# A change to a kernel

A Trainium2 kernel in raw Bass. Each change is traced through the code before it is run; then its result is given, and at the end why.

## The inputs

From the reference program:

~~~python
D_MODEL = 1024
BATCH = 1
SEQ = 512
DEPTH = 2
GRID_W = 64
CTX_LEN = 256
EPS = 1e-6
ROPE_BASE = 10000.0
QBLK = 128
GQA_HEADS = 4
GQA_KV_HEADS = 2
GQA_GROUP = GQA_HEADS // GQA_KV_HEADS
GQA_DIM = 64
NA_HEADS = 4
NA_DIM = 64
NA_WIN_ROWS = 8
NA_WIN_COLS = 16
DIFF_HEADS = 4
DIFF_QK_DIM = 32
DIFF_V_DIM = 64
MLA_HEADS = 4
MLA_NOPE = 64
MLA_ROPE = 32
MLA_V = 64
MLA_Q_LORA = 192
MLA_KV_LORA = 128
MIX_WIDTH = GQA_HEADS * GQA_DIM + NA_HEADS * NA_DIM + DIFF_HEADS * DIFF_V_DIM + MLA_HEADS * MLA_V
IN_SPLITS = (
    GQA_HEADS * GQA_DIM, GQA_KV_HEADS * GQA_DIM, GQA_KV_HEADS * GQA_DIM,
    NA_HEADS * NA_DIM, NA_HEADS * NA_DIM, NA_HEADS * NA_DIM,
    DIFF_HEADS * 2 * DIFF_QK_DIM, DIFF_HEADS * 2 * DIFF_QK_DIM, DIFF_HEADS * DIFF_V_DIM,
    MLA_Q_LORA, MLA_KV_LORA, MLA_ROPE,
)
IN_COLS = sum(IN_SPLITS)
N_EXPERTS = 16
MOE_GROUPS = 4
EXPERTS_PER_GROUP = N_EXPERTS // MOE_GROUPS
MOE_TOPK_GROUPS = 1
MOE_TOPK = 2
D_EXPERT = 256
D_SHARED = 256
~~~

The reference program's inputs, by name, type and shape:

~~~text
x: float32 [1, 512, 1024]
c: float32 [1, 1024]
ctx: float32 [1, 256, 1024]
c_ctx: float32 [1024]
w_mod: float32 [2, 1024, 6144]
b_mod: float32 [2, 6144]
norm_mix: float32 [2, 1024]
norm_ffn: float32 [2, 1024]
w_in: float32 [2, 1024, 2400]
w_out: float32 [2, 1024, 1024]
gqa_q_norm: float32 [2, 64]
gqa_k_norm: float32 [2, 64]
na_rel_bias: float32 [2, 4, 15, 31]
diff_lq1: float32 [2, 32]
diff_lk1: float32 [2, 32]
diff_lq2: float32 [2, 32]
diff_lk2: float32 [2, 32]
diff_subln: float32 [2, 64]
mla_q_norm: float32 [2, 192]
mla_w_q_up: float32 [2, 192, 384]
mla_kv_norm: float32 [2, 128]
mla_w_kv_up: float32 [2, 128, 512]
router_w: float32 [1024, 16]
router_b: float32 [16]
moe_w_gate: float32 [2, 16, 1024, 256]
moe_w_up: float32 [2, 16, 1024, 256]
moe_w_down: float32 [2, 16, 256, 1024]
shared_w_gate: float32 [2, 1024, 256]
shared_w_up: float32 [2, 1024, 256]
shared_w_down: float32 [2, 256, 1024]
final_norm: float32 [1024]
~~~

## The kernel

This version passes the check below. Parts that the changes do not touch are left out, as marked.

~~~python
import math
from contextlib import ExitStack
import numpy as np
import concourse.bass as bass
from concourse import mybir
ALU = mybir.AluOpType
ACT = mybir.ActivationFunctionType
AX = mybir.AxisListType
F32 = mybir.dt.float32
BF16 = mybir.dt.bfloat16
I32 = mybir.dt.int32
U32 = mybir.dt.uint32
P = 128
D = 1024
DEPTH = 2
SEQ = 512
CTX = 256
NTOK = SEQ + CTX
T = NTOK // P
TL = SEQ // P
TC = CTX // P
KT = D // P
# ... lines 23 to 26 left out
MCH = 512
NMCH = 6 * D // MCH
# ... lines 29 to 33 left out
NBK = [-(-((TOPK * n + NE * (P - 1)) // P) // 2) * 2 for n in (NTOK, SEQ)]
# ... lines 35 to 49 left out
def rounds_of(l):
    out = []
    for u in range(NTU + 4):
        for half in range(2):
            for kind, lag in LAGS[half]:
                if 0 <= u - lag < T and not (l and u - lag >= TL and kind in ("q", "mq")):
                    out.append((u, half, kind, u - lag))
    return out
ROUNDS = [rounds_of(l) for l in range(DEPTH)]
ROUND0 = [0, len(ROUNDS[0]), len(ROUNDS[0]) + len(ROUNDS[1])]
ROUND_NO = [{(kind, j): n for n, (_, _, kind, j) in enumerate(rounds)} for rounds in ROUNDS]
ROUND_V = [sum(kind == "q" for _, _, kind, _ in rounds) for rounds in ROUNDS]
ROUND_S = [len(rounds) - v for rounds, v in zip(ROUNDS, ROUND_V)]
# ... lines 63 to 68 stand in the diff
STEPS = [("d", 0), ("g", 0), ("d", 1), ("n", 0), ("d", 2), ("m", 0), ("d", 3), ("n", 1), ("g", 1), ("m", 1)]
NS = len(STEPS)
FIRST_PRODUCT = [sum(1 if kind == "d" else 2 for kind, _ in STEPS[:k]) for k in range(NS + 1)]
NPROD = FIRST_PRODUCT[NS]
JOBS = {3: ("g", 0), 4: ("c", 0), 5: ("n", 0), 7: ("m", 0), 8: ("c", 1), 9: ("n", 1), 10: ("g", 1), 11: ("m", 1)}
CARRIERS = [("d", 3), ("m", 1)]
PIECES = {2: (0, 3), 3: (3, 6), 4: (6, 7), 5: (7, 8), 6: (8, 11), 7: (11, 14), 8: (14, 15), 9: (15, 16)}
JOB_NO = {job: i for i, job in enumerate(JOBS.values())}
NJ = len(JOBS)
# ... lines 78 to 82 left out
def constants():
    parts, at = [], {}
    width = 0
    def add(name, a):
        nonlocal width
        a = np.asarray(a, np.float32).reshape(P, -1)
        at[name] = (width, width + a.shape[1])
# ... lines 90 to 95 left out
    for rot, heads in ((64, "64"), (32, "32")):
        half = rot // 2
        freqs = (np.float32(10000.0) ** (-np.arange(0, half, 2, dtype=np.float32) / np.float32(half))).astype(np.float32)
        cos = np.ones((NTOK, rot), np.float32)
        sin = np.zeros((NTOK, rot), np.float32)
# ... lines 101 to 120 left out
    for l, n in enumerate((NTOK, SEQ)):
        row = np.arange(TOPK)[None, None, :] * n + np.arange(n // P)[None, :, None] * P + p[:, None, None]
        add(f"pair_row{l}", row - NO_ROW)
    return np.concatenate(parts, 1), at
def span(start, size):
    return slice(start, start + size) if isinstance(start, int) else bass.ds(start, size)
class Count:
    def __init__(self, eng, sem, start):
        self.eng, self.sem, self.start, self.n = eng, sem, start, 0
    def done(self, ins):
        ins.then_inc(self.sem, 1)
# ... lines 132 to 135 left out
def program(nc, A, out):
    table, at = constants()
    cst_d = nc.inline_tensor(table, name="shape_constants").ap()
    dram = lambda n, s, d=F32: nc.dram_tensor(n, s, d, kind="Internal").ap()
    x_in = [A["tokens"]] + [dram(f"x_in{l}", (NTOK, D)) for l in range(1, DEPTH)]
    x_mix = [dram(f"x_mix{l}", ((NTOK, SEQ)[l], D)) for l in range(DEPTH)]
    h2_d = [dram(f"h2_{l}", ((NTOK, SEQ)[l], D)) for l in range(DEPTH)]
    y_d = [dram(f"y{l}", (TOPK * n, D)) for l, n in enumerate((NTOK, SEQ))]
# ... lines 144 to 147 left out
    mod_d = [dram(f"mod{l}", (2, 6 * D)) for l in range(DEPTH)]
    with ExitStack() as ctx:
        sb = lambda n, s, d=F32: ctx.enter_context(nc.sbuf_tensor(n, s, d))
        pb = lambda n, s: ctx.enter_context(nc.psum_tensor(n, s, F32))
        sem = lambda n: ctx.enter_context(nc.semaphore(n))
        cst = sb("cst", [P, table.shape[1]])
        C = lambda n: cst[:, at[n][0]:at[n][1]]
# ... lines 155 to 160 left out
        modcol = sb("modcol", [P, 2, 2, KT])
# ... lines 162 to 183 left out
        def region(start):
            at_ = [start]
            def take(*shape, parts=P):
                n = int(np.prod(shape))
                a = arena[0:parts, at_[0]:at_[0] + n]
                at_[0] += n
                assert at_[0] <= ARENA, (shape, at_[0])
                if len(shape) == 2:
                    a = a.rearrange("p (a b) -> p a b", a=shape[0])
                return a
            take.at = at_
            return take
        take = region(0)
        slot = [take(KT, 512) for _ in range(3)]
        HT_START = take.at[0]
        hT = take(KT, NTOK)
        SMALL_START = take.at[0]
        relpad = take(DEPTH * P, parts=62)
        junk = take(D // 2).bitcast(BF16)
        WIN_END = take.at[0]
        take = region(SMALL_START + DEPTH * P)
        lorT = take(3, P)
        kper = [take(32) for _ in range(2)]
        assert take.at[0] <= WIN_END
        panel = [slot[PANEL_SLOT[p]][:, :, 0:PANEL_W[p]] for p in range(len(PANELS))]
        take = region(WIN_END)
        qk = take(NSL, NTOK)
        VALS_START = take.at[0]
        vals = take(T, V_W)
        QKV_END = take.at[0]
        UM = [take(352) for _ in range(T)]
        UG = [take(384) for _ in range(3)]
# ... lines 216 to 218 left out
        xt = [take(D) for _ in range(2)]
# ... lines 220 to 222 left out
        MIX_END = take.at[0]
        take = region(QKV_END)
        UD = [take(512) for _ in range(2)]
        stD = [stM[b][:, 0:512] for b in range(2)]
        take = region(VALS_START)
        x_first = xt + [take(D) for _ in range(T - 2)]
        assert take.at[0] <= QKV_END
        take = region(WIN_END)
        mod_row0, mod_norm0 = take(NMCH, MODQ), take(4, MODQ)
        assert take.at[0] <= WIN_END + SL_AK * NTOK
# ... lines 233 to 238 stand in the diff
        take = region(0)
        mod_norm1 = take(4, MODQ)
        ROUTE_START = take.at[0]
        ROW1_START = HT_START + (T - 2) * D
        assert ROW1_START + NMCH * MODQ <= SMALL_START
        mod_row1 = arena[:, ROW1_START:ROW1_START + NMCH * MODQ].rearrange("p (n c) -> p n c", n=NMCH)
        def mod_rows_at(l, n):
            return mod_row1 if l and n < LATE else mod_row0
        def mod_norm_at(l, half):
            return (mod_norm1 if l and not half else mod_norm0)[:, 2 * half:2 * half + 2]
        take = region(0)
        bias_t = take(4, 16 * GRID_W)
        wout = take(KT, D)
        assert take.at[0] == HT_START
        vec = take(6, D)
        Pb = [take(NTOK)]
        assert take.at[0] <= WIN_END
        take = region(QKV_END)
        Pb += [take(NTOK) for _ in range(3)]
        PTa, PTb, PTd = take(NTOK), take(NTOK + 2 * P), [take(NTOK), take(NTOK + P)]
# ... lines 259 to 262 left out
        xa, xb = take(D), take(D)
        h2b = xa
        take = region(WIN_END)
        swg = take(KT, DE + NE)
        swu = take(KT, DE)
        swd = take(2, D)
        hs = [take(D) for _ in range(2)]
        hT2_all = take(2 * D)
        GEX_START = take.at[0]
        gex_all, hid_all = take(2 * DE), take(2 * DE)
        assert 3 * (DE + NE) <= 4 * DE
        hT2_more = arena[:, HT_START:HT_START + (T - 2) * D]
        hT2 = [a[:, b * D:(b + 1) * D].rearrange("p (a b) -> p a b", a=KT) for a, n in ((hT2_all, 2), (hT2_more, T - 2)) for b in range(n)]
        gex = [gex_all[:, b * DE:(b + 1) * DE] for b in range(2)]
        hid = [hid_all[:, b * DE:(b + 1) * DE] for b in range(2)]
        swd_g2 = [a.rearrange("p (a b) -> p a b", a=2) for a in (hT2_all, hT2_more[:, 2 * D:4 * D])]
        hidT = [take(2, P) for _ in range(2)]
        yb = [take(D) for _ in range(2)]
        X3_MORE = take.at[0]
        x3_more = [take(D) for _ in range(2)]
        G2_START = take.at[0]
        g2 = take(2, D)
        rb = take(NE)
        WGU_START = take.at[0]
        wgu = [take(2, KT * DE) for _ in range(2)]
        wdn = [take(2, D) for _ in range(2)]
# ... lines 289 to 295 stand in the diff
        s_gex = [a[:, i, :] for a in s_gex3 for i in range(3)]
        wts = take(T, 2)
        slotf = take(T, 2)
        block_of = take(T, 2)
        gidx = take(T)
        eidx = take(T, 2)
        wsum = take(T)
        nblk, bend, bbase, count_e = take(NE), take(NE), take(NE), take(NE)
        bexp = take(NBK[0] + 1)
# ... lines 305 to 311 left out
        take = region(ROUTE_START)
        from_block, in_block, in_place = take(TOPK * T, NBK[0] + 1), take(TOPK * T, NBK[0]), take(TOPK * T, P)
        score, selb, oh0, oh1, both, tmp16, tots, offs, posn = [take(T, NE) for _ in range(9)]
# ... lines 315 to 318 left out
        assert take.at[0] <= 512 * KT, take.at[0]
        take = region(ROW1_START + NMCH * MODQ + 3 * SW)
        cmpb = take(NBK[0] + 1, NE)
        assert take.at[0] <= WIN_END, take.at[0]
        take = region(WIN_END)
        y12 = [take(2, D) for _ in range(T)]
        assert take.at[0] <= X3_MORE
        take = region(2 * KT * 512)
        x3 = [take(D) for _ in range(T - 2)] + x3_more
        assert take.at[0] <= HT_START
        gate = hT2_more[:, 0:D]
        fgain = x3_more[0]
        c_junk = [x3_more[1], slot[0][:, 0:2, :].rearrange("p a b -> p (a b)")]
        S0, S1, PT = pb("S0", [P, 1024]), pb("S1", [P, 1024]), pb("PT", [P, 1024])
        B6, B7 = pb("B6", [P, 512]), pb("B7", [P, 512])
        ubank = [S0[:, 0:512], S0[:, 512:1024], S1[:, 0:512], S1[:, 512:1024]]
        gbank = [B7, B6, S0[:, 0:512], S0[:, 512:1024], S1[:, 0:512], S1[:, 512:1024]]
        rbank = [B7[:, :], PT[:, 0:512], PT[:, 512:1024]]
        consts_in, tables_in, cond_in = sem("consts_in"), sem("tables_in"), sem("cond_in")
        cs_ready = sem("cs_ready")
        zeros_set, rel_step = sem("zeros_set"), sem("rel_step")
# ... lines 340 to 346 stand in the diff
                 "xa_in", "scored", "neg_max", "exp_done", "rinv_ready", "comb_done", "p_tr", "pt_v", "pt_s", "pv_done", "o_v", "o_s",
                 "v_o", "d_stat", "d_rs", "rinv_wide", "d_fin", "op_mm", "res_mul", "x1_ready", "x1_sq",
                 "h2_scaled", "h2_ready", "x1_stored", "h2_stored", "s_g2_in",
                 "s_w_in", "hs_in0", "hs_in1", "x1_in", "s_tr", "s_t_v", "s_t_s", "s_g", "s_u", "s_ex",
                 "v_s", "s_hid", "s_ht", "s_hts", "s_scaled", "s_d", "s_ob",
                 "v_r", "r_mat", "r_cum", "r_took", "r_slots", "r_hot", "g_x", "r_tab", "r_weighed", "r_ready",
                 "e_gu_in0", "e_gu_in1", "e_dn_in0", "e_dn_in1", "e_idx", "e_row_idx", "spare_seen", "e_tr", "e_t_v", "e_t_s", "e_g", "e_u", "e_ex", "v_e",
                 "e_hid", "e_ht", "e_htv", "e_d", "e_y", "v_gate",
                 *[f"c_y_in{t}" for t in range(T)], "c_x_in", "v_c", "c_x3", "c_stored0", "c_stored1", "c_sq", "c_mean",
# ... lines 356 to 375 left out
        def keys_only(l, t):
            return l and t >= TL
        def tiles_of(l):
            return T if l == 0 else TL
        def keys_of(t):
            return NTOK if t < TL else CTX
# ... lines 382 to 402 left out
        def s_bank(l, t):
            return (S1 if t == T - 1 else PT) if l == 0 else (PT, S1)[t % 2]
# ... lines 405 to 421 left out
        def mod_in(l, n):
            loads = [k if k < 4 else k % 2 for k in range(NMCH)] + [0, 1, 2, 0] + [k % 2 for k in range(LATE, NMCH)]
            at_ = NMCH * l + n
            return loads[at_], 16 * loads[:at_ + 1].count(loads[at_])
        def pair_counts(eng, l):
            eng.wait_ge(s["r_ready"], l + 1)
            least = TOPK * (NTOK, SEQ)[l] // P // 2
# ... lines 429 to 436 left out
        def _(sp):
            sp.dma_start(csrc[:, 0, :], A["c"].rearrange("a (p k) -> (a p) k", k=KT)).then_inc(cond_in, 16)
            sp.dma_start(csrc[:, 1, :], A["c_ctx"].rearrange("(p k) -> p k", k=KT)).then_inc(cond_in, 16)
            first = at["ident"][1]
            sp.dma_start(cst[:, 0:first], cst_d[:, 0:first]).then_inc(consts_in, 16)
            for l in range(DEPTH):
# ... lines 443 to 449 left out
                def mod_load(l, n, free):
                    if free:
                        sp.wait_ge(s["mod_mm"], free + NMCH * l)
                    src = A["w_mod"][l].rearrange("(p k) n -> p k n", k=KT)[:, :, span(n * MCH, MCH)]
                    sp.dma_start(mod_w[l][n], src).then_inc(s[f"mod_w_in{mod_in(l, n)[0]}"], 16)
                def mod_store(l):
                    sp.wait_ge(s["mod_gain"], 2 * l + 2)
                    for r in range(2):
                        sp.dma_start(mod_d[l][r, 2 * D:6 * D].rearrange("(n q c) -> q n c", q=4, c=MODQ),
                                     mod_row0[r:P:32, 4:NMCH]).then_inc(s["mod_stored"], 16)
                    sp.wait_ge(s["mod_stored"], 32 * (l + 1))
                def win_load(l, p, after=None):
                    if after is not None:
                        sp.wait_ge(s["u_mm"], UNIT0[l] + after)
                    w_in = A["w_in"][l].rearrange("(k p) n -> p k n", k=KT)
                    at_ = 0
                    for first, width in PANELS[p]:
                        sp.dma_start(panel[p][:, :, at_:at_ + width], w_in[:, :, first:first + width]).then_inc(s["win_in"][p], 16)
                        at_ += width
                def x_load(t):
                    sp.dma_start(x_first[t], x_in[0][t * P:(t + 1) * P, :]).then_inc(s[X_IN[t]], 16)
                def gain_load(l):
# ... lines 472 to 475 left out
                    for h in range(6):
                        gain = A["gqa_q_norm"] if h < 4 else A["gqa_k_norm"]
                        sp.dma_start(gains[:, h, :], gain[l].partition_broadcast(P)).then_inc(s["wsmall_in"], 16)
                    sp.dma_start(lgain[:, 0:192], A["mla_q_norm"][l].partition_broadcast(P)).then_inc(s["wsmall_in"], 16)
                    sp.dma_start(lgain[:, 192:320], A["mla_kv_norm"][l].partition_broadcast(P)).then_inc(s["wsmall_in"], 16)
                def small_load(l):
                    sp.dma_start(wqu[0:96], A["mla_w_q_up"][l].rearrange("(k p) n -> p k n", p=96)).then_inc(s["wsmall_in"], 16)
                    sp.dma_start(wkvu, A["mla_w_kv_up"][l]).then_inc(s["wsmall_in"], 16)
                if l == 0:
                    for n in range(4):
                        mod_load(0, n, 0)
                    sp.wait_ge(zeros_set, 2)
                    mod_rows(0, 0, NMCH, (0, 1))
# ... lines 489 to 495 left out
                    sp.dma_start(cst[:, first:], cst_d[:, first:]).then_inc(tables_in, 16)
                    gain_load(0)
                    small_load(0)
                    mod_load(0, 4, 2)
# ... lines 500 to 504 left out
                    for n in range(5, 7):
                        mod_load(0, n, n)
                    win_load(0, 2, T)
                    sp.wait_ge(rel_step, 16 * (DEPTH + 1))
                    sp.dma_start(rel_copies, rel_d[0].partition_broadcast(GRID_W)).then_inc(rel_step, 16)
                    for n in range(7, 10):
                        mod_load(0, n, n)
                    win_load(0, 3, 2 * T)
                    for n in range(10, NMCH):
                        mod_load(0, n, n)
                    win_load(0, 4, 3 * T)
                    mod_store(0)
# ... lines 517 to 529 stand in the diff
                sp.wait_ge(s["u_mm"], UNIT0[l] + NTU)
                if l == 0:
                    sp.wait_ge(rel_step, 16 * (DEPTH + 2))
                for h in range(4):
                    for r2 in range(2):
                        src = bass.AP(rel_copies.tensor, (1 + h * 15 - r2) * REL_ROW + l * P + GRID_W - 1,
                                      [[REL_COPY - 1, GRID_W], [REL_ROW, 16], [1, GRID_W]])
                        dst = bias_t[r2 * GRID_W:(r2 + 1) * GRID_W, h, :]
                        sp.dma_start(dst.rearrange("p (j c) -> p j c", c=GRID_W), src).then_inc(s["bias_in"], 16)
                sp.wait_ge(s["u_mm"], UNIT0[l + 1])
# ... lines 540 to 542 left out
                sp.dma_start(wout[:, 2:KT, :], A["w_out"][l][2 * P:D, :].rearrange("(k p) n -> p k n", p=P)).then_inc(s["wout_in"], 16)
                for stream in range(2):
                    for n, w in enumerate((2, 4, 3)):
                        sp.dma_start(vec[:, 3 * stream + n, :], mod_d[l][stream, w * D:(w + 1) * D].partition_broadcast(P)).then_inc(s["vec_in"], 16)
                wait_all_rounds(sp, l)
                nt = T if l == 0 else TL
                gend = T * l + nt
                def att_rows(t, first, meanwhile=None):
                    rows = span(t * P, P)
                    if not first:
# ... lines 553 to 568 left out
                def s_first_loads():
# ... lines 570 to 575 left out
                    for stream in range(2):
                        sp.dma_start(g2[:, stream, :], mod_d[l][stream, 5 * D:6 * D].partition_broadcast(P)).then_inc(s["s_g2_in"], 16)
                    if l == 0:
                        sp.wait_ge(s["op_mm"], 2 * gend)
                        for n in range(2):
                            mod_load(1, n, 0)
# ... lines 582 to 608 left out
                if l == 0:
                    mod_rows(1, 0, LATE, (0,))
                    mod_load(1, 2, 0)
                    mod_load(1, 3, 1)
# ... lines 613 to 615 left out
                    sp.wait_ge(s["mod_mm"], NMCH + 2)
                    in_load(1, 1, e1)
                    sp.wait_ge(s["mod_mm"], NMCH + 3)
                    down_load(0, e0)
                    down_load(1, e1)
                    sp.wait_ge(s["mod_mm"], NMCH + 4)
# ... lines 622 to 634 left out
                for b in range(2):
                    sp.wait_ge(e_stored[l][b], 16 * (pairs_1 + 1))
                    sp.sem_inc(s["spare_seen"], 1)
                gc = lambda t: t + T * l
                dst = (lambda rows: x_in[l + 1][rows, :]) if l < DEPTH - 1 else (lambda rows: out[0, rows, :])
                for t in range(nt):
                    for j in range(TOPK):
                        sp.dma_start(y12[t][:, j, :], y_d[l][j * P * nt + t * P:j * P * nt + (t + 1) * P, :]).then_inc(s[f"c_y_in{t}"], 16)
                if l == 0:
# ... lines 644 to 649 stand in the diff
                    sp.dma_start(dst(span(t * P, P)), x3[t]).then_inc(s[f"c_stored{t % 2}"], 16)
                for b in range(2):
                    sp.wait_ge(s[f"c_stored{b}"], 16 * (gend // 2))
        @block.scalar
        def _(act):
            act.wait_ge(cond_in, 32)
            act.activation(ctmp[:, :, :], csrc[:, :, :], ACT.Exp, scale=-1.0).then_inc(s["small_exp"], 1)
            for l in range(DEPTH):
                g = lambda t: t + T * l
                def square(t):
                    if l:
                        act.wait_ge(s["c_x3"], t + 1)
                    else:
                        act.wait_ge(s[X_IN[t]], 16 if t < 2 else 16 * (T - 2))
                    if t:
                        act.wait_ge(s["ssq"], g(t))
                    act.activation(junk, x3[t] if l else x_first[t], ACT.Square, scale=D ** -0.5,
# ... lines 667 to 673 stand in the diff
                def evac_unit(u):
                    p, t = divmod(u, T)
                    here, ko = slice(t * P, t * P + P), keys_only(l, t)
                    act.wait_ge(s["u_mm"], UNIT0[l] + u + 1)
                    bank = ubank[u % 4]
                    if p == 0:
                        c0 = 192 if ko else 0
                        ins = act.activation(UM[t][:, c0:352], bank[:, c0:352], ACT.Copy)
                    if p == 1:
                        if l and t == 0:
                            act.wait_ge(s["c_x3"], T)
                            for b in range(2):
                                act.wait_ge(s[f"c_stored{b}"], 16 * (T // 2))
                        ins = act.activation(vals[:, t, V_N:V_N + 512], bank, ACT.Copy)
                    if p == 2:
# ... lines 689 to 692 left out
                        ins = act.activation(UG[t % 3][:, c0:384], bank[:, c0:384], ACT.Copy)
                    if p == 3:
# ... lines 695 to 699 left out
                        ins = act.activation(UD[t % 2][:, c0:512], bank[:, c0:512], ACT.Copy)
                    ins.then_inc(s["u_evac"], 1)
                def evac_nb(n):
                    kind, i, c0, c1 = NB_UNITS[l][n]
                    act.wait_ge(s["u_mm"], UNIT0[l] + NTU + n + 1)
# ... lines 705 to 707 left out
                    act.activation(to, nb_bank(n)[:, 0:c1 - c0], ACT.Copy, scale=1.0 if kind == "k" else 64 ** -0.5).then_inc(s["u_evac"], 1)
# ... lines 709 to 712 left out
                def evac_round(r, kind, j):
# ... lines 714 to 716 left out
                    if kind == "lor":
                        if not ko:
                            act.activation(lorT[0:96, 0:2, :], bank[0:96, 0:256].rearrange("p (n c) -> p n c", n=2), ACT.Copy)
                        ins = act.activation(lorT[:, 2, :], bank[:, 256:384], ACT.Copy)
                    if kind == "kv":
                        k3 = bank.rearrange("p (h c) -> p h c", h=4)
                        act.activation(stM[j % 2][:, 0:384].rearrange("p (h c) -> p h c", h=4)[:, :, 0:64], k3[:, :, 0:64], ACT.Copy)
                        ins = act.activation(vals[:, j, V_M:V_M + 256].rearrange("p (h c) -> p h c", h=4), k3[:, :, 64:128], ACT.Copy)
                    if kind in ("mk", "mq"):
                        sl = SL_MK if kind == "mk" else SL_MQ
                        ins = act.activation(qk[0:96, sl:sl + 4, here], bank[0:96, :].rearrange("p (n c) -> p n c", n=4), ACT.Copy)
                    if kind == "g":
                        n = 1 if ko else 3
                        ins = act.activation(qk[:, SL_AK:SL_AK + n, here], by_slot(n), ACT.Copy)
                    if kind == "d":
                        ins = act.activation(qk[:, SL_DK:SL_DK + 2, here], by_slot(2), ACT.Copy)
                        if not ko:
# ... lines 734 to 745 stand in the diff
                    if u + 1 < T:
                        evac_hT(u + 1)
                    evac_rounds(u, 0)
                    evac_unit(u)
                    evac_rounds(u, 1)
                for n in range(NB_AHEAD):
                    evac_nb(n)
                    evac_rounds(NTU + n, 0)
# ... lines 754 to 765 left out
                def out_product(t, k):
# ... lines 767 to 774 left out
                    act.activation(t_buffer(k, 1)[:, 0:width], PT[:, 0:width], ACT.Copy).then_inc(s["pt_s"], 1)
# ... lines 776 to 780 left out
                def x1_square(t):
                    act.wait_ge(s["x1_ready"], g(t) + 1)
                    act.activation(h2b, xb, ACT.Square, scale=D ** -0.5, accum_out=h2s[:, 0:1]).then_inc(s["x1_sq"], 1)
# ... lines 784 to 801 left out
                def s_half(t):
# ... lines 803 to 805 left out
                    act.activation(hT2[t][:, 4:8, :].rearrange("p a b -> p (a b)"), (S1 if t == 1 else PT)[:, 512:1024], ACT.Copy).then_inc(s["s_t_s"], 1)
# ... lines 807 to 826 left out
                def x_half(blk, b):
                    act.wait_ge(s["e_tr"], ge(blk) + 1)
                    act.activation(XT[b][:, 4:8, :].rearrange("p a b -> p (a b)"), PT[:, 512:1024], ACT.Copy).then_inc(s["e_t_s"], 1)
# ... lines 830 to 843 left out
                if l == DEPTH - 1:
                    for t in range(TL):
# ... lines 846 to 848 left out
                        act.activation(c_junk[t % 2], x3[t], ACT.Square, scale=D ** -0.5, accum_out=h2s[:, t % 2:t % 2 + 1]).then_inc(s["c_sq"], 1)
        @block.tensor
        def _(pe):
            pe.wait_ge(cs_ready, 3)
            for l in range(DEPTH):
                g = lambda t: t + T * l
                def mod_product(l, n, bank):
                    which, count = mod_in(l, n)
                    pe.wait_ge(s[f"mod_w_in{which}"], count)
                    for k in range(KT):
                        for q in range(4):
                            mm = pe.matmul(bank[32 * q:32 * q + 32, 0:MODQ], cs[:, k, :], mod_w[l][n][:, k, q * MODQ:(q + 1) * MODQ],
                                           start=k == 0, stop=k == KT - 1)
                    mm.then_inc(s["mod_mm"], 1)
                def mod_turn(l, bank):
                    pe.wait_ge(s["mod_gain"], 2 * l + 1)
                    for n in range(4):
                        tr = pe.transpose(bank[:, n * MODQ:(n + 1) * MODQ], mod_rows_at(l, n)[:, n, :], ident)
                    tr.then_inc(s["mod_tr"], 1)
                def transpose_x(t):
# ... lines 869 to 874 stand in the diff
                    tr.then_inc(s["hT_tr"], 1)
                if l == 0:
                    for n in range(4):
                        if n >= 2:
                            pe.wait_ge(s["mod_row"], n - 1)
                        mod_product(0, n, (B6, B7)[n % 2])
                    pe.wait_ge(consts_in, 16)
                    mod_turn(0, S0)
                def prep_rounds(u, half):
# ... lines 884 to 915 left out
                    if kind == "g":
                        pe.wait_ge(s["g_ready"], g(j) + 1)
                        copies(stG[j % 2], 1 if ko else 3, P)
                    if kind == "d":
                        pe.wait_ge(s["d_ready"], g(j) + 1)
                        copies(stD[j % 2], 2 if ko else 4, P)
                def unit(u):
                    p, t = divmod(u, T)
                    c0 = (192, 0, 256, 256)[p] if keys_only(l, t) else 0
# ... lines 925 to 930 stand in the diff
                        pe.wait_ge(s["u_evac"], UNIT0[l] + u - 3)
                    for half in range(2):
                        for k in range(4 * half, 4 * half + 4):
                            mm = pe.matmul(ubank[u % 4][:, c0:PANEL_W[p]], hT[:, k, t * P:(t + 1) * P], panel[p][:, k, c0:],
                                           start=k == 0, stop=k == KT - 1)
                        if half:
                            mm.then_inc(s["u_mm"], 1)
                        if not half and u + 1 < T:
                            transpose_x(u + 1)
                        if mod is not None and not half:
                            pe.wait_ge(s["mod_row"], NMCH * l + mod)
                            mod_product(l, mod, B6)
                        prep_rounds(u, half)
                def nb_unit(n):
# ... lines 945 to 947 left out
                    pe.wait_ge(s["u_evac"], UNIT0[l] + NTU + (n - 3 if n < NB_AHEAD else n))
                    w0 = P * i + (256 if kind == "k" else 0)
                    for k in range(KT):
                        mm = pe.matmul(nb_bank(n)[:, 0:c1 - c0], panel[4][:, k, w0:w0 + P], hT[:, k, c0:c1], start=k == 0, stop=k == KT - 1)
                    mm.then_inc(s["u_mm"], 1)
                transpose_x(0)
                for u in range(NTU):
                    if u == 7:
                        pe.wait_ge(s["wsmall_in"], 16 * 10 * (l + 1))
# ... lines 957 to 962 left out
                def score(t, k):
# ... lines 964 to 966 left out
                    if kind == "d":
                        maps = [(slice(r0 + 32 * m, r0 + 32 * m + 32), SL_DK + i // 2, SL_DQ + i // 2) for m in range(2)]
# ... lines 969 to 978 left out
                    if t == 0 and kind == "n":
                        pe.wait_ge(s["u_evac"], UNIT0[l] + NTU + NB_FOR[i])
                    if k in (5, 9):
                        pe.wait_ge(s["o_s"], S_JOBS * g(t) + (1 if k == 5 else 2))
                        pe.matmul(S0[:, NTOK:NTOK + 2], dSq, C("mean64"), start=True, stop=True)
                    for c0, m in order:
# ... lines 985 to 988 left out
                        mm = pe.matmul((S0, S1)[m][:, c0:c1], qk[rows, qs, cols], qk[rows, ks, NTOK - nk + c0:NTOK - nk + c1],
# ... lines 990 to 992 left out
                def product(t, k, m):
# ... lines 994 to 1001 left out
                    for c0 in range(0, nk, P):
                        tr = pe.transpose(PT[:, c0:c0 + P], p_buffer(k, m)[:, c0:c0 + P], ident)
                    if m and kind != "d":
                        pe.wait_ge(s["rinv_wide"], 6 * g(t) + sum(j != "d" for j, _ in STEPS[:k + 1]))
                        tr = pe.transpose(PT[:, nk:nk + P], rwide[k % 2].rearrange("p a b -> p (a b)"), ident)
                    if (kind, i) in CARRIERS:
# ... lines 1008 to 1010 left out
                        tr = pe.transpose(PT[:, c0:c0 + P], dwide[c].rearrange("p a b -> p (a b)"), ident)
                    tr.then_inc(s["p_tr"], 1)
                def values(t, job):
# ... lines 1014 to 1027 left out
                    for j in range(nk // P):
                        for m in range(2):
                            mm = pe.matmul(B6[64 * m:64 * m + 64, 0:P], vals[:, (NTOK - nk) // P + j, v0 + 64 * m:v0 + 64 * m + 64],
# ... lines 1031 to 1046 left out
                pe.wait_ge(s["u_evac"], UNIT0[l] + NTU + NB_AHEAD)
                wait_all_rounds(pe, l)
                nt = tiles_of(l)
                for n in range(NS * nt + 3):
                    t, k = divmod(n, NS)
                    pieces = range(*PIECES[k]) if t and t < nt and k in PIECES else []
                    if n == NS + 2:
                        pe.wait_ge(s["u_evac"], UNIT0[l + 1])
# ... lines 1055 to 1072 left out
                nt = T if l == 0 else TL
# ... lines 1074 to 1080 left out
                def s_turn(t):
# ... lines 1082 to 1090 left out
                    for j in range(KT):
                        tr = pe.transpose((S1 if t == 1 else PT)[:, j * P:(j + 1) * P], x8[:, j, :], ident)
# ... lines 1093 to 1106 left out
                def s_down(t):
# ... lines 1108 to 1113 left out
                    pe.wait_ge(s["s_scaled"], 3 if l else 1 if t < TL else 2)
# ... lines 1115 to 1144 left out
                if l == 0:
                    for t in range(nt):
# ... lines 1147 to 1151 left out
                        if t < 3:
                            n = (0, 2, 3)[t]
                            pe.wait_ge(s["mod_row"], NMCH + n)
# ... lines 1155 to 1159 left out
                        if t == 0:
                            pe.wait_ge(s["mod_row"], NMCH + 1)
# ... lines 1162 to 1164 left out
                        if t == 2:
                            pe.wait_ge(s["mod_row"], NMCH + 4)
# ... lines 1167 to 1185 left out
                def e_turn(blk, u, b, first):
                    pe.wait_ge(e_x_in[l][b], 16 * (u + 1))
                    if not first:
# ... lines 1189 to 1191 left out
                    for j in range(KT):
                        tr = pe.transpose(PT[:, j * P:(j + 1) * P], x8[:, j, :], ident)
# ... lines 1194 to 1207 left out
                def e_block(blk, u, b, more, first):
                    pe.wait_ge(s[f"e_gu_in{b}"], 32 * (u + 1 + NBK[0] // 2 * l))
                    if first and b:
                        pe.wait_ge(s["s_ob"], gend)
                    if l or not first:
# ... lines 1213 to 1216 left out
                    last = not first or b
# ... lines 1218 to 1224 left out
                    if first and b == 0:
                        if l == 0:
                            pe.wait_ge(s["modcol_set"], 2)
# ... lines 1228 to 1242 left out
        def _(pool):
# ... lines 1244 to 1255 left out
            for l in range(DEPTH):
                g = lambda t: t + T * l
                def rstd_of(l, t):
                    g = lambda t: t + T * l
                    pool.wait_ge(s["ssq"], g(t) + 1)
                    small.done(pool.tensor_tensor(meansq[:, t:t + 1], sumsq[:, t:t + 1], eps8[:, 0:1], ALU.add)).sync()
                    pool.tensor_tensor(rstd[:, t:t + 1], meansq[:, t:t + 1], halfs[:, 0:1], ALU.pow).then_inc(s["rstd_ready"], 1)
# ... lines 1263 to 1315 left out
                nt = T if l == 0 else TL
# ... lines 1317 to 1321 left out
                def e_gather(blk, b, first):
                    if not first:
# ... lines 1324 to 1358 left out
                else:
                    for t in range(TL):
                        pool.wait_ge(s["c_sq"], t + 1)
                        if t >= 2:
                            pool.wait_ge(s["c_x3"], T + t - 1)
# ... lines 1364 to 1368 left out
        def _(dve):
# ... lines 1370 to 1377 left out
            prep_ch.done(dve.reciprocal(ctmp[:, :, :], ctmp[:, :, :])).sync()
            dve.wait_ge(cs_ready, 1)
            for r in range(2):
                dve.tensor_tensor(cs[:, :, r], csrc[:, r, :], ctmp[:, r, :], ALU.mult).then_inc(cs_ready, 1)
            for l in range(DEPTH):
                g = lambda t: t + T * l
                def normalise(l, t):
                    dve.wait_ge(s["rstd_ready"], t + T * l + 1)
                    if l and t >= 2:
# ... lines 1387 to 1392 stand in the diff
                    if l and n == LATE:
                        dve.wait_ge(s["mod_rows_in"], 16 * 14)
                    dve.wait_ge(s["mod_mm"], n + 1 + NMCH * l)
                    row = mod_rows_at(l, n)[:, n, :]
                    dve.tensor_tensor(row, bank[:, 0:MODQ], row, ALU.add).then_inc(s["mod_row"], 1)
                def mod_gain(l, half):
                    n = (2, 8)[half]
                    dve.wait_ge(s["mod_row"], n + 2 + NMCH * l)
                    a = mod_rows_at(l, n)[:, n:n + 2, :]
                    dve.scalar_tensor_tensor(a, a, 1.0, mod_norm_at(l, half), ALU.add, ALU.mult).then_inc(s["mod_gain"], 1)
                def modcol_of(l, bank):
                    dve.wait_ge(s["mod_tr"], l + 1)
                    src = bank[:, 0:4 * MODQ].rearrange("p (w k x) -> p w k x", w=2, x=32)[:, :, :, 0:2]
                    dve.tensor_copy(modcol.rearrange("p r w k -> p w k r"), src).then_inc(s["modcol_set"], 1)
                if l == 0:
                    for n in range(2):
                        mod_row(0, n, (B6, B7)[n])
                    for t in range(2):
                        normalise(0, t)
                    for n in range(2, 4):
# ... lines 1413 to 1418 stand in the diff
                    stab = sin[rot][:, span(t, 1), :].rearrange("p o (a h c) -> p (o a) h c", a=2, h=2)
                    a3 = tmpA[:, 0:heads * rot].rearrange("p (h c) -> p h c", h=heads)
                    ch.done(dve.tensor_tensor(a3, x, ctab.to_broadcast([P, heads, rot]), ALU.mult))
                    x5 = x.rearrange("p h (a b c) -> p h a b c", a=2, b=2)
                    b5 = tmpB[:, 0:heads * rot].rearrange("p (h a b c) -> p h a b c", h=heads, a=2, b=2)
                    for half in range(2):
                        tab = stab[:, :, half, :].unsqueeze(1).to_broadcast([P, heads, 2, q])
                        ch.done(dve.tensor_tensor(b5[:, :, :, half, :], x5[:, :, :, 1 - half, :], tab, ALU.mult))
                    ch.sync()
# ... lines 1428 to 1435 left out
                def lor_stats(t):
                    u, b = UM[t], t % 2
                    dve.wait_ge(s["u_evac"], UNIT0[l] + t + 1)
# ... lines 1439 to 1446 left out
                def lor_apply(t):
                    u, b = UM[t], t % 2
                    if t == 0:
                        dve.wait_ge(s["wsmall_in"], 16 * 10 * (l + 1))
# ... lines 1451 to 1469 left out
                def gqa_stats(t):
                    u, h0 = UG[t % 3], 4 if keys_only(l, t) else 0
                    dve.wait_ge(s["u_evac"], UNIT0[l] + 2 * T + t + 1)
# ... lines 1473 to 1490 left out
                def diff_apply(t):
                    b = t % 2
                    dve.wait_ge(s["u_evac"], UNIT0[l] + 3 * T + t + 1)
                    if t >= 2:
                        dve.wait_ge(s["round_tr"], round_at(l, "d", t - 2))
                    if t == 0:
                        dve.wait_ge(s["round_tr"], max(round_at(l, kind, j) for kind, j in ROUND_NO[l] if kind in ("mk", "mq")))
                    for half in range(1 if keys_only(l, t) else 2):
                        src = UD[b][:, 256 - 256 * half:512 - 256 * half]
                        rope(prep_ch, heads_of(src, 8), t, 32, 8, [(0, 8, heads_of(stD[b][:, 256 * half:256 * half + 256], 8))])
                        prep_ch.sync()
                    dve.sem_inc(s["d_ready"], 1)
# ... lines 1503 to 1508 stand in the diff
                        if mods[u] == NMCH - 1:
                            mod_gain(l, 1)
                    if l == 0 and u == 5:
                        dve.wait_ge(tables_in, 16)
                    if 0 <= u - 5 < T:
                        lor_stats(u - 5)
                    if 0 <= u - 6 < T:
                        lor_apply(u - 6)
# ... lines 1517 to 1524 left out
                nt = T if l == 0 else TL
# ... lines 1526 to 1535 left out
                def maxima(t, k):
                    nk, n, (kind, h) = keys_of(t), NS * g(t) + k, STEPS[k]
                    for m in range(2):
                        Sm = (S0, S1)[m]
                        dve.wait_ge(s["scored"], 2 * n + m + 1)
                        if m == 0 and k in (5, 9):
                            c = int(k == 9)
                            att_ch.sync()
                            dve.scalar_tensor_tensor(dvar[:, c, :], dvar[:, c, :], EPS, S0[:, NTOK:NTOK + 2], ALU.mult, ALU.add).then_inc(s["d_stat"], 1)
                        if kind == "n" and nk == NTOK:
# ... lines 1546 to 1569 left out
                def out_product(t, k):
# ... lines 1571 to 1573 left out
                    dve.tensor_copy(PTa[:, 0:nk], PT[:, 0:nk]).then_inc(s["pt_v"], 1)
                def normalisers(t, k):
# ... lines 1576 to 1581 left out
                    if kind == "d":
# ... lines 1583 to 1586 left out
                        if i % 2:
                            first = rsum[:, 8 * (i // 2):8 * (i // 2) + 5:4]
                            att_ch.done(dve.tensor_tensor(dvar[:, i // 2, :], first, first, ALU.mult))
                def gated(t, c):
# ... lines 1591 to 1595 left out
                    dve.tensor_tensor(xb[:, c * 512:(c + 1) * 512], B7[:, :], vec[:, 0 if t < TL else 3, c * 512:(c + 1) * 512],
# ... lines 1597 to 1601 left out
                def h2_scale(t):
                    dve.wait_ge(s["g_x"], 2 * g(t) + 2)
                    dve.scalar_tensor_tensor(h2b, xb, h2s[:, 1:2], vec[:, 1 if t < TL else 4, :], ALU.mult, ALU.mult).then_inc(s["h2_scaled"], 1)
                def h2_shift(t):
                    dve.wait_ge(s["h2_scaled"], g(t) + 1)
                    dve.tensor_tensor(h2b, h2b, vec[:, 2 if t < TL else 5, :], ALU.add).then_inc(s["h2_ready"], 1)
# ... lines 1608 to 1638 left out
                def s_half(t):
                    dve.wait_ge(s["s_tr"], g(t) + 1)
                    dve.tensor_copy(hT2[t][:, 0:4, :].rearrange("p a b -> p (a b)"), (S1 if t == 1 else PT)[:, 0:512]).then_inc(s["s_t_v"], 1)
# ... lines 1642 to 1652 left out
                def s_scale_down(stream):
                    dve.tensor_tensor(swd_g2[l], swd, g2[:, stream, :].unsqueeze(1).to_broadcast([P, 2, D]), ALU.mult).then_inc(s["s_scaled"], 1)
# ... lines 1655 to 1667 left out
                step = lambda ins: ch.done(ins).sync()
# ... lines 1669 to 1850 left out
                def x_half(blk, b):
                    dve.wait_ge(s["e_tr"], ge(blk) + 1)
                    dve.tensor_copy(XT[b][:, 0:4, :].rearrange("p a b -> p (a b)"), PT[:, 0:512]).then_inc(s["e_t_v"], 1)
# ... lines 1854 to 1857 left out
                def e_out(blk, u, b, first):
                    if l == 0:
                        row_gate(blk, not first or b == 1)
                    dve.wait_ge(s["e_d"], ge(blk) + 1)
                    if not first:
# ... lines 1863 to 1867 left out
                def e_block(blk, u, b, more, first, out_first):
                    last = not first or b
# ... lines 1870 to 1897 left out
                def c_tile(t):
                    ch = Count(dve, s["v_c"], g(t))
                    dve.wait_ge(s[f"c_y_in{t}"], 16 * TOPK * (l + 1))
                    ch.done(dve.tensor_tensor(x3[t], x3[t], y12[t][:, 0, :], ALU.add)).sync()
                    dve.tensor_tensor(x3[t], x3[t], y12[t][:, 1, :], ALU.add).then_inc(s["c_x3"] if l < DEPTH - 1 else c_sum, 1)
                def c_final(t, b):
                    if t == 0:
                        dve.wait_ge(s["c_x_in"], 16)
                    dve.wait_ge(s["c_rs"], t + 1)
# ... lines 1907 to 1918 stand in the diff
                        if t:
                            c_final(t - 1, (t - 1) % 2)
                    c_final(nt - 1, (nt - 1) % 2)
_INS = ["tokens", "c", "c_ctx", "w_mod", "b_mod", "norm_mix", "norm_ffn", "w_in", "w_out",
        "gqa_q_norm", "gqa_k_norm", "na_rel_bias", "diff_lq1", "diff_lk1", "diff_lq2", "diff_lk2", "diff_subln",
        "mla_q_norm", "mla_w_q_up", "mla_kv_norm", "mla_w_kv_up", "router_w", "router_b",
        "moe_w_gate", "moe_w_up", "moe_w_down", "shared_w_gate", "shared_w_up", "shared_w_down", "final_norm"]
def kernel(**inputs):
    import concourse.bacc as bacc
# ... lines 1928 to 1935 left out
    out = nc.dram_tensor("out", (1, SEQ, D), F32, kind="ExternalOutput").ap()
    program(nc, A, out)
    return run_bass_kernel_spmd(nc, [arrays], core_ids=[0]).results[0]["out"]
~~~

## The check

Each version is built for the chip and then run in the instruction-level simulator with its race detector on. The run must end, and the outputs must be finite and agree with the reference within bounds. A version can fail by a data race, a semaphore race, a deadlock, NaN or inf, wrong values, a read of memory that it has not written, or a refusal by the build. The simulator fills memory that was never written with NaN and refuses most reads of bytes that still belong to an earlier tile.

## Change 1, to the kernel above

~~~diff
--- before.py
+++ after.py
@@ -63,6 +63,7 @@
 MODS_AT = {3: 4, 5: 5, 7: 6, 9: 7, 11: 8, 13: 9, 15: 10, 17: 11}
 MODQ = MCH // 4
 LATE = 4
+EVAC_S = 5
 MODS_LATE = {u + 2: n for u, n in MODS_AT.items()}
 SL_NK, SL_NQ, SL_AK, SL_AQ, SL_DK, SL_DQ, SL_MK, SL_MQ, NSL = 0, 2, 4, 5, 7, 9, 11, 15, 19
 V_A, V_N, V_D, V_M, V_W = 0, 128, 384, 640, 896
@@ -233,6 +234,9 @@
         take = region(HT_START)
         mod_w2 = take(KT, MCH)
         assert take.at[0] <= SMALL_START
+        take = region(WIN_END + 2 * D)
+        mod_w5 = take(KT, MCH)
+        assert take.at[0] <= WIN_END + (SL_DK + 1) * NTOK
         take = region(QKV_END)
         mod_w3 = take(KT, MCH)
         assert take.at[0] <= QKV_END + 6 * 352 + 3 * 384 + 2 * 768 + 2 * 384
@@ -289,7 +293,8 @@
         xg, XT = hs, hT2[0:2]
         hs_of = [hs + [wgu[0].rearrange("p a b -> p (a b)")[:, i * D:(i + 1) * D] for i in range(n - 3)] + [h2b] for n in (T, TL)]
         mod_late = [slot[1]] + [arena[:, WGU_START + i * KT * MCH:WGU_START + (i + 1) * KT * MCH].rearrange("p (a b) -> p a b", a=KT) for i in (1, 2)]
-        mod_w = [first + [slot[2]] * (NMCH - 4) for first in ([slot[0], slot[2], mod_w2, mod_w3], mod_late + [slot[1]])]
+        mod_w = [[slot[0], slot[2], mod_w2, mod_w3] + [slot[2]] * (NMCH - 4),
+                 mod_late + [slot[1], mod_w5, slot[2], mod_w5, slot[2], mod_w5] + [slot[2]] * (NMCH - 9)]
         SW = DE + NE
         gex_more = arena[:, ROW1_START + NMCH * MODQ:ROW1_START + NMCH * MODQ + 3 * SW]
         s_gex3 = [a.rearrange("p (t c) -> p t c", c=SW) for a in (gex_more, arena[:, GEX_START:GEX_START + 3 * SW])]
@@ -340,7 +345,7 @@
         c_sum = sem("c_sum")
         X_IN = ["x_in0", "x_in1"] + ["x_rest_in"] * (T - 2)
         NAMES = ["mod_w_in0", "mod_w_in1", "mod_w_in2", "mod_w_in3", "mod_w_in4", "mod_rows_in", "mod_mm", "mod_row", "mod_gain", "mod_stored",
-                 "mod_tr", "modcol_set", "wsmall_in", *sorted(set(X_IN)), "ssq", "rstd_ready", "xn_done", "hT_tr", "hT_evac", "u_mm", "u_evac",
+                 "mod_tr", "modcol_set", "wsmall_in", *sorted(set(X_IN)), "ssq", "rstd_ready", "xn_done", "hT_tr", "hT_evac", "hT_evac_v", "u_mm", "u_evac",
                  "m_stats", "m_r", "lor_ready", "k_ready", "k_copied", "g_stats", "g_r", "g_ready", "d_ready",
                  "round_tr", "round_s", "round_v", "v_prep", "pool_step",
                  "bias_in", "lam_in", "bias_ready", "wout_in", "vec_in", "small_exp", "v_lam",
@@ -517,13 +522,13 @@
                 else:
                     mod_rows(1, LATE, NMCH, (1,))
                     sp.wait_ge(s["xn_done"], 2 * T - 2)
-                    mod_load(1, 4, 0)
-                    mod_load(1, 5, 5)
+                    mod_load(1, 5, 0)
                     win_load(1, 2, T)
                     for n in range(6, 9):
-                        mod_load(1, n, n)
+                        mod_load(1, n, n - 1)
                     win_load(1, 3, 2 * T)
-                    for n in range(9, NMCH):
+                    mod_load(1, 9, 8)
+                    for n in range(10, NMCH):
                         mod_load(1, n, n)
                     win_load(1, 4, 3 * T)
                     mod_store(1)
@@ -644,6 +649,8 @@
                     small_load(1)
                 spare_pairs(sp, l, pairs, [("e_gu_in0", 32), ("e_gu_in1", 32), ("e_dn_in0", 16), ("e_dn_in1", 16)])
                 if l == 0:
+                    sp.wait_ge(s["c_x3"], 3)
+                    mod_load(1, 4, 0)
                     sp.wait_ge(s["c_x3"], T)
                 for t in range(nt):
                     sp.wait_ge(s["c_x3"], gc(t) + 1)
@@ -667,7 +674,7 @@
                                    accum_out=sumsq[:, t:t + 1]).then_inc(s["ssq"], 1)
                 def evac_hT(t):
                     act.wait_ge(s["hT_tr"], g(t) + 1)
-                    for j in range(KT):
+                    for j in range(EVAC_S):
                         ins = act.activation(hT[:, j, t * P:(t + 1) * P], PT[:, j * P:(j + 1) * P], ACT.Identity,
                                              bias=modcol[:, int(t >= TL), 0, j:j + 1], scale=modcol[:, int(t >= TL), 1, j:j + 1])
                     ins.then_inc(s["hT_evac"], 1)
@@ -734,12 +741,9 @@
                             ins = act.activation(qk[:, SL_DQ:SL_DQ + 2, here], bank[:, 256:512].rearrange("p (n c) -> p n c", n=2), ACT.Copy, scale=32 ** -0.5)
                     ins.then_inc(s["round_s"], 1)
                 square(0)
-                if l == 0:
-                    square(1)
+                square(1)
                 act.wait_ge(s["modcol_set"], l + 1)
                 evac_hT(0)
-                if l:
-                    square(1)
                 for u in range(NTU):
                     if u + 2 < T:
                         square(u + 2)
@@ -869,6 +873,7 @@
                     pe.wait_ge(s["xn_done"], g(t) + 1)
                     if t:
                         pe.wait_ge(s["hT_evac"], g(t))
+                        pe.wait_ge(s["hT_evac_v"], g(t))
                     xs = (xt[t % 2] if l else x_first[t]).rearrange("p (k n) -> p k n", k=KT)
                     for j in range(KT):
                         tr = pe.transpose(PT[:, j * P:(j + 1) * P], xs[:, j, :], ident)
@@ -925,6 +930,7 @@
                     mod = (MODS_LATE if l else MODS_AT).get(u)
                     if p == 0:
                         pe.wait_ge(s["hT_evac"], g(t) + 1)
+                        pe.wait_ge(s["hT_evac_v"], g(t) + 1)
                     if t == 0:
                         pe.wait_ge(s["win_in"][p], 16 * len(PANELS[p]) * (l + 1))
                     if u >= 4:
@@ -1387,6 +1393,14 @@
                         dve.wait_ge(s["hT_tr"], T * l + t - 1)
                     src, to = (x3[t], xt[t % 2]) if l else (x_first[t], x_first[t])
                     dve.tensor_scalar(to, src, rstd[:, t:t + 1], None, ALU.mult).then_inc(s["xn_done"], 1)
+                def evac_hT(l, t):
+                    dve.wait_ge(s["hT_tr"], t + T * l + 1)
+                    if t == 0:
+                        dve.wait_ge(s["modcol_set"], l + 1)
+                    mods = modcol[:, int(t >= TL), :, :]
+                    for j in range(EVAC_S, KT):
+                        ins = dve.tensor_scalar(hT[:, j, t * P:(t + 1) * P], PT[:, j * P:(j + 1) * P], mods[:, 1, j:j + 1], mods[:, 0, j:j + 1], ALU.mult, ALU.add)
+                    ins.then_inc(s["hT_evac_v"], 1)
                 def mod_row(l, n, bank):
                     if n == 0:
                         dve.wait_ge(s["mod_rows_in"], 16 * (10 if l else 6))
@@ -1413,6 +1427,7 @@
                         mod_row(0, n, (B6, B7)[n % 2])
                     mod_gain(0, 0)
                     modcol_of(0, S0)
+                    evac_hT(0, 0)
                 def rope(ch, x, t, rot, heads, outs):
                     q = rot // 4
                     ctab = cos[rot][:, span(t, 1), :]
@@ -1503,6 +1518,8 @@
                 for u in range(NTU + 2):
                     if l == 0 and u + 2 < T:
                         normalise(0, u + 2)
+                    if l == 0 and u + 1 < T:
+                        evac_hT(0, u + 1)
                     mods = MODS_LATE if l else MODS_AT
                     if u in mods:
                         mod_row(l, mods[u], B6[:, :])
@@ -1907,12 +1924,14 @@
                     dve.scalar_tensor_tensor(x3[t], x3[t], h2s[:, 2 + b:3 + b], fgain, ALU.mult, ALU.mult).then_inc(s["c_x3"], 1)
                 if l < DEPTH - 1:
                     c_tile(0)
+                    c_tile(1)
                     normalise(1, 0)
-                    c_tile(1)
-                    for t in range(2, nt):
-                        c_tile(t)
-                        normalise(1, t - 1)
-                    normalise(1, nt - 1)
+                    for t in range(nt):
+                        if t + 2 < nt:
+                            c_tile(t + 2)
+                        evac_hT(1, t)
+                        if t + 1 < nt:
+                            normalise(1, t + 1)
                 else:
                     for t in range(nt):
                         c_tile(t)
~~~

### Trace

1. Hunks in diff order:
 - `EVAC_S = 5` is added.
 - `mod_w5` is added at `WIN_END + 2*D`, 4096 words.
 - `mod_w[1]` alternates `mod_w5` (n=4,6,8) with `slot[2]` (5,7,9..11).
 - Semaphore `hT_evac_v` is added.
 - SP at l=1 drops the load of n=4, issues n=5 first, and n=6..9 wait for `n - 1`.
 - SP at the end of l=0 waits `c_x3 >= 3` and loads n=4.
 - ACT evacuates j=0..4, and `square(1)` moves ahead of the `modcol_set` wait in layer 1 too.
 - PE adds `hT_evac_v` waits in `transpose_x` and in p=0 units.
 - DVE gains `evac_hT` (j=5..7), one call after `modcol_of(0, S0)` and one per `u`.
 - The l=0 to l=1 join on DVE is reordered.

2. List length for `mod_w[1]`: 3 + 6 + (12-9) = 12 = NMCH. The indices are 3→slot[1], 4→w5, 5→slot[2], 6→w5, 7→slot[2], 8→w5, 9..11→slot[2].

3. What lies under `mod_w5`? It covers WIN_END+2048..6144. `mod_row0` and `mod_norm0` take 12*128 + 4*128 = 2048 words, so they end exactly where it begins. `y12[1]` is 2048..4096 and `y12[2]` is 4096..6144. The load waits `c_x3 >= 3`, and the third increment hangs on the second add of `c_tile(2)`, after both reads of `y12[2]`. `y12[3]` begins at 6144. The first load of n=4 is closed by that wait.

4. When does layer 1 overwrite `mod_w5`? The words fall in qk slots 2..7 (2048/768 = 2.67 up to 8): NQ, AK, AQ, DK. The last product from it is n=8, in unit 13, from `MODS_LATE`. NQ is written by `evac_nb`, after unit 23. DK needs `UD`, from unit 18. AK and AQ need group "g", whose first unit is 12. PE issues `mod_product` in unit 13 before `prep_rounds(13, 0)`, and the Trainium skill's TensorE page has matmuls complete in program order. A round issued at (13,0) or later is therefore ordered. Only (12,1) would break this. The `LAGS` line is left out; a round at (12,1) would ask for DVE statistics of a bank PE has just finished, and no printed line shows it.

5. Reuse of the two buffers. After layer 0's products, `mod_mm` is 12.
 - n=6 waits 17: products 0..4 done, w5 free.
 - n=7 waits 18: product 5 done, slot[2] free.
 - n=8 waits 19: product 6 done.
 - n=9 waits 20: product 7 done.
 - n=10 waits 22 and n=11 waits 23, each after the previous user of slot[2].
 
 n=5 enters slot[2], which held `x3[0..3]` (4*1024 = 4096 words). `xn_done >= 10` means tiles 0..3 were normalised, and SP itself waited both `c_stored` counts to 48.

6. Can one semaphore mix two loads? `mod_in` gives n=4,6,8,10 semaphore 0 and n=5,7,9,11 semaphore 1. Load 6 follows product 4, load 7 product 5, load 8 product 6, load 9 product 7. Load 10 waits for product 9, beyond 8; load 11 waits for 10. Load 4 reuses semaphore 0 of n=3, whose `mod_row` precedes `c_tile` on DVE, and PE had waited before that product. At most one load per semaphore is outstanding.

7. SP order: the n=6 wait is met in unit 5, n=7 in unit 7, n=8 in unit 9, and they are needed in units 9, 11 and 13. `win_load(1,3)` waits u_mm for 12 units and is needed in unit 18. n=9 is then free at once and is needed in unit 15. No cycle.

8. DVE at the join: c0, c1, n0, then (c2,e0,n1), (c3,e1,n2), (c4,e2,n3), (c5,e3,n4), (e4,n5), (e5). e0 needs transpose 0, which needs n0 and `square(0)`. `modcol_set` 2 came earlier, since a PE block in layer 0 waits for it. n1 needs `square(1)`, now ahead on ACT and waiting c_x3=2, already issued. e1 needs `transpose_x(1)` in unit 0, which waits xn_done 8, hT_evac 7 and hT_evac_v 7; all precede. `square(3)` at u=1 needs c3, which is ahead of e1. The middle trip closes.

9. Does SP's `c_x3 >= T` now close a loop? c5 comes after e2, which needs unit 1 on PE, hence panel 0 of layer 1. The layer 1 branch of SP contains no `win_load(1,0)`, and lines 644 to 649 contain none, so it is issued earlier, before the wait. No cycle follows.

10. e5 needs unit 4's transpose before DVE enters its layer 1 loop. Would PE need that loop sooner? The first rounds need `lor_apply` at DVE u=6. In layer 0 DVE already cannot pass u=5 without product 5 of unit 5, so with the same `LAGS` rounds cannot stand in units 0..4. `ubank` reuse in unit 4 waits on ACT only.

11. Layer 0: e(0,0) follows `modcol_of`. At u=3, `evac_hT(0,4)` comes before `mod_row(0,4)`, and PE in unit 3 transposes tile 4 before the product. Same order. At u=4 tile 5 is the last.

12. hT bytes: DVE writes j=5..7, words 3840..6144 of hT. `mod_w2` reaches 4096; DVE has waited products 2 and 3. In layer 1 `mod_row1` lies there; its transposes on PE precede hT_tr=7. Every unit of p=0 waits both semaphores to g(t)+1, so later units and `nb_unit` see all tiles. PT is rewritten only after both waits. Later rounds on PT follow unit 5, which waits for tile 5.

13. Operands: `modcol` index 1 multiplies and index 0 adds, as scale and bias do on ACT. `mods[:, 1, j:j+1]` is [P,1] fp32. DVE has one PSUM tensor input, and its output is in SBUF. Legal.

14. PSUM banks: PT columns 512..1023 are one bank. ACT reads j=4 (512..639), DVE reads j=5..7 (640..1023), and both wait for `hT_tr`, for tile 0 for `modcol_set` too. The PSUM page of the Trainium skill says that even two reads from different engines collide in one bank and quadrant. Does anything order them? Nothing does. ACT reaches j=4 only after four activations, at least 186 + 107 ns each by the skill's ScalarE page, overlapped by about 93: about 0.8 µs. DVE needs about three times (120+128)/0.96 = 258 ns, about 0.78 µs. The reads would meet only narrowly, or when DVE comes late. They touch disjoint bytes and neither writes, so no value depends on their order. This is a real chip hazard; whether the detector counts read against read is not settled by the printed lines.

15. Weighing: waits, counts, buffers and arithmetic close. The riskiest new bytes are `mod_w5` over `y12[1..2]`, closed by `sp.wait_ge(s["c_x3"], 3)`. The open hazard is the shared bank of PT between ACT's j=4 and DVE's j=5..7, which would be a bank conflict if reads are counted. With no write and no shared byte, a pass is somewhat more likely.

Verdict before the run: it passes the check (chance of passing: 60 in 100).

### Result

The version failed with a data race.

~~~text
PsumBankConflict: PSUM bank conflict (core 0): DVE READ(PT) and the earlier Activation READ(PT) both use PSUM bank 5, partitions 0-31, and nothing orders them: the earlier instruction is Activation instruction #8 and engine DVE is only synchronized with Activation instructions through #3.
Prior Instruction I-699 : ACT Activation out=[dt.float32@arena_set+15360:[[49928, 128], [1, 128]]] in=[dt.float32@PT_set+512:[[1024, 128], [1, 128]], dt.float32@modcol_set+4:[[32, 128], [1, 1]], dt.float32@modcol_set+12:[[32, 128], [1, 1]], 0] func=ActivationFunctionType.Identity  update:S[hT_evac]++1
Current Instruction I-9741 : DVE TensorScalarPtr wait:S[modcol_set]>=1 out=[dt.float32@arena_set+16128:[[49928, 128], [1, 128]]] in=[dt.float32@PT_set+640:[[1024, 128], [1, 128]], dt.float32@modcol_set+13:[[32, 128], [1, 1]], dt.float32@modcol_set+5:[[32, 128], [1, 1]]] op0=AluOpType.mult reverse0=False op1=AluOpType.add reverse1=False apply_transpose=False is_tensor_scalar_addr=False is_scalar_tensor_tensor=False is_tensor_tensor_scan=False negate_second_output=False 
~~~

## Trying a fix

Step 14 found this fault. Activation instruction #8, I-699, reads `PT` from column 512 for j=4; DVE I-9741 reads from 640 for j=5, same bank 5. `EVAC_S = 5` splits inside that bank; 4 gives each engine one bank, as `x_half` already does.

~~~diff
--- before.py
+++ after.py
@@ -64,5 +64,5 @@
 MODQ = MCH // 4
 LATE = 4
-EVAC_S = 5
+EVAC_S = 4
 MODS_LATE = {u + 2: n for u, n in MODS_AT.items()}
 SL_NK, SL_NQ, SL_AK, SL_AQ, SL_DK, SL_DQ, SL_MK, SL_MQ, NSL = 0, 2, 4, 5, 7, 9, 11, 15, 19
~~~

ACT now reads `PT` columns 0 to 511 and DVE 512 to 1023, in both layers, with no bank in common. The waits and counts do not change. DVE newly writes `hT` words 3072 to 3840 for j=4; the transposes that it waits for follow the PE readers of `hT2[5]`, so that looks closed. The remaining risk is a second fault which the early stop hid, such as `mod_w5` under a left-out round or the layer join. Chance of passing: 76 in 100.

The patched version passed the check.

The run confirms that a split at j=4 clears the bank conflict and that no second fault lay behind it in the check. The patched version was not run on a chip. The patch cures the fault by separating the banks, without adding a wait. ACT and DVE can still overlap; the change gives up only one of ACT's five column groups per tile, j=4, which DVE takes over. The PE readers of `hT2[5]`, on which the try's argument for DVE's new `hT` words rests, stand in lines that are left out, so for those words the evidence is the pass. The same constant serves both layers.

## Why change 1 failed

The deciding rule is in the message and in the Trainium skill's PSUM page: two engines that access one bank and quadrant need an order, even when both only read and their columns are disjoint. Waiting for the same `hT_tr` gives them none between each other. Before the change, ACT alone evacuated all eight j in `evac_hT`.

By that page, overlapping ACT and DVE reads raised `PSUM_COLLISION` and mostly returned wrong data. A chip is exposed whenever the two overlap, though this kernel was not run on one.

The trace in hindsight. Step 14 found the exact pair and wrote "Nothing does" about its order. It then left open "whether the detector counts read against read", and step 15 leaned to a pass because there was "no write and no shared byte". The check's wording lists "a data race" and does not name bank conflicts, but the PSUM page cited in step 14 counts reads against reads, at disjoint columns too. Step 14's "so no value depends on their order" was therefore false: by that page, colliding readers mostly get wrong data. The kernel's other split evacuations, `x_half` and `s_half`, cut at column 512, one bank per engine, and the patched version does the same.

The timing in step 14 was also wrong. Each activation takes two pointer operands, so by the ScalarE page it costs 186 + 2*93 + 107 = 479 ns, or about 386 ns with the overlap. Four take about 1.5 µs, not 0.8. DVE's three reads, about 0.78 µs by the step's formula, could then finish first if both started together, but no wait makes them do so. A time estimate orders nothing in either direction. The counts in steps 3 and 5 and the order in step 8 hold.

To carry over. When an evacuation from PSUM is split between ACT and DVE, convert the split index to columns and check that it falls on a 512-column fp32 bank edge, or that a wait orders the two. Two engines' reads of one bank and quadrant collide when they overlap in time, even at disjoint columns.
